# Batching small TensorE work in the decoder step: prompt index dots packed several to a PSUM bank, full-array head-norm matmuls, sample logits issued in pairs

A Trainium2 kernel in raw Bass, reviewed for correctness before it was run.

## The reference

~~~python
import math
import jax, jax.numpy as jnp
from jax import lax
import numpy as np
D_MODEL = 2048
BATCH = 1
SEQ = 256
DEPTH = 2
DEC_BATCH = 8
DEC_SEQ = 1
PAST_LEN = 2048
PAGE_SIZE = 128
SSM_W = 1024
SSM_GROUP = 16
SSM_GROUPS = SSM_W // SSM_GROUP
SSM_P = 64
DT_MIN = 0.001
DT_MAX = 0.1
N_HEADS = 8
N_KV_HEADS = 4
HEAD_DIM = 128
GQA_GROUP = N_HEADS // N_KV_HEADS
ATT_W = N_HEADS * HEAD_DIM
KV_W = N_KV_HEADS * HEAD_DIM
N_IDX_HEADS = 16
IDX_DIM = 64
IDX_SCALE = (IDX_DIM * N_IDX_HEADS) ** -0.5
TOPK_MAX = 256
Q_BLOCK = 128
ROPE_THETA = 10000.0
N_BRANCH = 2
BR_W = SSM_W
IN_SIZES = (SSM_W, ATT_W, KV_W, KV_W, N_IDX_HEADS * IDX_DIM, IDX_DIM, N_IDX_HEADS)
IN_COLS = SSM_W + ATT_W + 2 * KV_W + N_IDX_HEADS * IDX_DIM + IDX_DIM + N_IDX_HEADS + N_BRANCH * D_MODEL
D_FF = -(-8 * D_MODEL // (3 * 256)) * 256
EPS = 1e-6
kernel_name = "hybrid_s5_dsa_gated_decoder_step"
def rmsnorm(x, g):
    xf = x.astype(jnp.float32)
    y = xf * lax.rsqrt(jnp.mean(xf * xf, axis=-1, keepdims=True) + EPS)
    return (y * g.astype(jnp.float32)).astype(x.dtype)
def rope(x, pos):
    half = x.shape[-1] // 2
    freqs = ROPE_THETA ** (-jnp.arange(half, dtype=jnp.float32) / half)
    ang = pos.astype(jnp.float32)[:, None] * freqs[None, :]
    cos = jnp.cos(ang)[None, :, None, :]
    sin = jnp.sin(ang)[None, :, None, :]
    xf = x.astype(jnp.float32)
    x1, x2 = xf[..., :half], xf[..., half:]
    return jnp.concatenate([x1 * cos - x2 * sin, x2 * cos + x1 * sin], axis=-1).astype(x.dtype)
def s5_discretize(a_re, a_im, log_dt, b_re, b_im):
    dt = jnp.exp(log_dt.astype(jnp.float32))[:, None]
    lr, li = a_re.astype(jnp.float32), a_im.astype(jnp.float32)
    mag = jnp.exp(lr * dt)
    ab_re, ab_im = mag * jnp.cos(li * dt), mag * jnp.sin(li * dt)
    zr, zi = ab_re - 1.0, ab_im
    den = lr * lr + li * li
    fr = (zr * lr + zi * li) / den
    fi = (zi * lr - zr * li) / den
    br, bi = b_re.astype(jnp.float32), b_im.astype(jnp.float32)
    bb_re = fr[..., None] * br - fi[..., None] * bi
    bb_im = fr[..., None] * bi + fi[..., None] * br
    return ab_re, ab_im, bb_re, bb_im
def s5_combine(e1, e2):
    a1r, a1i, b1r, b1i = e1
    a2r, a2i, b2r, b2i = e2
    return (a2r * a1r - a2i * a1i, a2r * a1i + a2i * a1r,
            a2r * b1r - a2i * b1i + b2r, a2r * b1i + a2i * b1r + b2i)
def s5_scan(u, h0_re, h0_im, a_re, a_im, log_dt, b_re, b_im, c_re, c_im, d):
    nb, s = u.shape[0], u.shape[1]
    uf = u.astype(jnp.float32).reshape(nb, s, SSM_GROUPS, SSM_GROUP)
    ab_re, ab_im, bb_re, bb_im = s5_discretize(a_re, a_im, log_dt, b_re, b_im)
    bu_re = jnp.einsum('bsgw,gpw->bsgp', uf, bb_re)
    bu_im = jnp.einsum('bsgw,gpw->bsgp', uf, bb_im)
    h0r, h0i = h0_re.astype(jnp.float32), h0_im.astype(jnp.float32)
    bu_re = bu_re.at[:, 0].add(ab_re * h0r - ab_im * h0i)
    bu_im = bu_im.at[:, 0].add(ab_re * h0i + ab_im * h0r)
    aa_re = jnp.broadcast_to(ab_re, bu_re.shape)
    aa_im = jnp.broadcast_to(ab_im, bu_im.shape)
    _, _, h_re, h_im = lax.associative_scan(s5_combine, (aa_re, aa_im, bu_re, bu_im), axis=1)
    y = (jnp.einsum('bsgp,gwp->bsgw', h_re, c_re.astype(jnp.float32))
         - jnp.einsum('bsgp,gwp->bsgw', h_im, c_im.astype(jnp.float32)))
    y = y.reshape(nb, s, SSM_W) + d.astype(jnp.float32) * u.astype(jnp.float32)
    return y.astype(u.dtype), h_re[:, -1], h_im[:, -1]
def sparse_attend(q, q_idx, w_idx, q_pos, k_idx_all, gather_kv):
    nb, t = q.shape[0], q.shape[1]
    n_keys = k_idx_all.shape[1]
    topk = min(TOPK_MAX, n_keys // 4)
    dots = jnp.einsum('bthd,bsd->bths', q_idx.astype(jnp.float32), k_idx_all.astype(jnp.float32))
    score = jnp.einsum('bth,bths->bts', w_idx.astype(jnp.float32), jax.nn.relu(dots)) * IDX_SCALE
    admissible = jnp.arange(n_keys)[None, :] <= q_pos[:, None]
    score = jnp.where(admissible[None], score, -jnp.inf)
    top_val, top_idx = lax.top_k(score, topk)
    valid = jnp.isfinite(top_val)
    k_sel, v_sel = gather_kv(top_idx)
    qg = q.reshape(nb, t, N_KV_HEADS, GQA_GROUP, HEAD_DIM).astype(jnp.float32)
    logits = jnp.einsum('btkgd,btnkd->btkgn', qg, k_sel.astype(jnp.float32)) * (HEAD_DIM ** -0.5)
    logits = jnp.where(valid[:, :, None, None, :], logits, -jnp.inf)
    p = jax.nn.softmax(logits, axis=-1)
    o = jnp.einsum('btkgn,btnkd->btkgd', p, v_sel.astype(jnp.float32))
    return o.reshape(nb, t, ATT_W).astype(q.dtype)
def attend_prompt(q, k, v, q_idx, k_idx, w_idx, pos):
    nb, s = q.shape[0], q.shape[1]
    n_blocks = s // Q_BLOCK
    bidx = jnp.arange(nb)[:, None, None]
    def gather(idx):
        return k[bidx, idx], v[bidx, idx]
    def to_blocks(a):
        return jnp.moveaxis(a.reshape((nb, n_blocks, Q_BLOCK) + a.shape[2:]), 1, 0)
    def one_block(args):
        qb, qib, wb, pb = args
        return sparse_attend(qb, qib, wb, pb, k_idx, gather)
    out = lax.map(one_block, (to_blocks(q), to_blocks(q_idx), to_blocks(w_idx), pos.reshape(n_blocks, Q_BLOCK)))
    return jnp.moveaxis(out, 0, 1).reshape(nb, s, ATT_W)
def make_sample_attend(cache_k_l, cache_v_l, cache_kidx_l, page_table):
    def attend(q, k_new, v_new, q_idx, k_idx_new, w_idx, pos):
        nb, t = q.shape[0], q.shape[1]
        past = page_table.shape[1] * PAGE_SIZE
        kidx_past = cache_kidx_l[page_table].reshape(nb, past, IDX_DIM)
        k_idx_all = jnp.concatenate([kidx_past.astype(k_idx_new.dtype), k_idx_new], axis=1)
        bidx = jnp.arange(nb)[:, None, None]
        def gather(idx):
            in_past = (idx < past)[..., None, None]
            pidx = jnp.minimum(idx, past - 1)
            phys = page_table[bidx, pidx // PAGE_SIZE]
            off = pidx % PAGE_SIZE
            nidx = jnp.clip(idx - past, 0, t - 1)
            ks = jnp.where(in_past, cache_k_l[phys, off].astype(k_new.dtype), k_new[bidx, nidx])
            vs = jnp.where(in_past, cache_v_l[phys, off].astype(v_new.dtype), v_new[bidx, nidx])
            return ks, vs
        return sparse_attend(q, q_idx, w_idx, pos, k_idx_all, gather)
    return attend
def trunk_layer(x, pos, h0_re, h0_im, attend, norm_mix, w_in, q_norm, k_norm,
                a_re, a_im, log_dt, b_re, b_im, c_re, c_im, d, w_glu, w_branch, w_out,
                norm_ffn, w_ffn_up, w_ffn_down):
    nb, s = x.shape[0], x.shape[1]
    xn = rmsnorm(x, norm_mix)
    proj = xn @ w_in
    u, q, k, v, qi, ki, wi, gl = jnp.split(proj, np.cumsum(IN_SIZES).tolist(), axis=-1)
    q = rope(rmsnorm(q.reshape(nb, s, N_HEADS, HEAD_DIM), q_norm), pos)
    k = rope(rmsnorm(k.reshape(nb, s, N_KV_HEADS, HEAD_DIM), k_norm), pos)
    v = v.reshape(nb, s, N_KV_HEADS, HEAD_DIM)
    qi = rope(qi.reshape(nb, s, N_IDX_HEADS, IDX_DIM), pos)
    ki = rope(ki.reshape(nb, s, 1, IDX_DIM), pos)[:, :, 0]
    y_att = attend(q, k, v, qi, ki, wi, pos)
    y_ssm, h_re, h_im = s5_scan(u, h0_re, h0_im, a_re, a_im, log_dt, b_re, b_im, c_re, c_im, d)
    y_ssm = jax.nn.gelu(y_ssm)
    y_ssm = y_ssm * jax.nn.sigmoid(y_ssm @ w_glu)
    gates = jax.nn.sigmoid(gl.astype(jnp.float32)).reshape(nb, s, N_BRANCH, D_MODEL)
    merged = gates[:, :, 0] * (y_ssm @ w_branch[0]) + gates[:, :, 1] * (y_att @ w_branch[1])
    x = x + merged.astype(x.dtype) @ w_out
    hn = rmsnorm(x, norm_ffn)
    gate, up = jnp.split(hn @ w_ffn_up, 2, axis=-1)
    x = x + (jax.nn.silu(gate) * up) @ w_ffn_down
    return x, k, v, ki, h_re, h_im
def setup_inputs(seed: int = 0) -> dict:
    key = jax.random.key(seed)
    ks = jax.random.split(key, 32)
    n_pages = PAST_LEN // PAGE_SIZE
    n_used = DEC_BATCH * n_pages
    n_pool = n_used + max(1, n_used // 4)
    f32 = jnp.float32
    def nrm(k, shape, scale=1.0):
        return jax.random.normal(k, shape, f32) * scale
    page_table = jax.random.permutation(ks[7], n_pool)[:n_used].reshape(DEC_BATCH, n_pages).astype(jnp.int32)
    a_im_base = math.pi * jnp.arange(SSM_P, dtype=f32)
    return {
        "x_prompt": nrm(ks[0], (BATCH, SEQ, D_MODEL)),
        "x_sample": nrm(ks[1], (DEC_BATCH, DEC_SEQ, D_MODEL)),
        "cache_k": nrm(ks[2], (DEPTH, n_pool, PAGE_SIZE, N_KV_HEADS, HEAD_DIM)),
        "cache_v": nrm(ks[3], (DEPTH, n_pool, PAGE_SIZE, N_KV_HEADS, HEAD_DIM)),
        "cache_kidx": nrm(ks[4], (DEPTH, n_pool, PAGE_SIZE, IDX_DIM)),
        "state_ssm_re": nrm(ks[5], (DEPTH, DEC_BATCH, SSM_GROUPS, SSM_P), 0.1),
        "state_ssm_im": nrm(ks[6], (DEPTH, DEC_BATCH, SSM_GROUPS, SSM_P), 0.1),
        "page_table": page_table,
        "norm_mix": 1.0 + nrm(ks[8], (DEPTH, D_MODEL), 0.02),
        "w_in": nrm(ks[9], (DEPTH, D_MODEL, IN_COLS), D_MODEL ** -0.5),
        "q_norm": 1.0 + nrm(ks[10], (DEPTH, HEAD_DIM), 0.02),
        "k_norm": 1.0 + nrm(ks[11], (DEPTH, HEAD_DIM), 0.02),
        "ssm_a_re": -0.5 + nrm(ks[12], (DEPTH, SSM_GROUPS, SSM_P), 0.01),
        "ssm_a_im": a_im_base + nrm(ks[13], (DEPTH, SSM_GROUPS, SSM_P), 0.01),
        "ssm_log_dt": jax.random.uniform(ks[14], (DEPTH, SSM_GROUPS), f32, math.log(DT_MIN), math.log(DT_MAX)),
        "ssm_b_re": nrm(ks[15], (DEPTH, SSM_GROUPS, SSM_P, SSM_GROUP), (2 * SSM_GROUP) ** -0.5),
        "ssm_b_im": nrm(ks[16], (DEPTH, SSM_GROUPS, SSM_P, SSM_GROUP), (2 * SSM_GROUP) ** -0.5),
        "ssm_c_re": nrm(ks[17], (DEPTH, SSM_GROUPS, SSM_GROUP, SSM_P), SSM_P ** -0.5),
        "ssm_c_im": nrm(ks[18], (DEPTH, SSM_GROUPS, SSM_GROUP, SSM_P), SSM_P ** -0.5),
        "ssm_d": nrm(ks[19], (DEPTH, SSM_W)),
        "w_glu": nrm(ks[20], (DEPTH, SSM_W, SSM_W), SSM_W ** -0.5),
        "w_branch": nrm(ks[21], (DEPTH, N_BRANCH, BR_W, D_MODEL), BR_W ** -0.5),
        "w_out": nrm(ks[22], (DEPTH, D_MODEL, D_MODEL), D_MODEL ** -0.5),
        "norm_ffn": 1.0 + nrm(ks[23], (DEPTH, D_MODEL), 0.02),
        "w_ffn_up": nrm(ks[24], (DEPTH, D_MODEL, 2 * D_FF), D_MODEL ** -0.5),
        "w_ffn_down": nrm(ks[25], (DEPTH, D_FF, D_MODEL), D_FF ** -0.5),
    }
def reference(x_prompt, x_sample, cache_k, cache_v, cache_kidx, state_ssm_re, state_ssm_im, page_table,
              norm_mix, w_in, q_norm, k_norm, ssm_a_re, ssm_a_im, ssm_log_dt, ssm_b_re, ssm_b_im,
              ssm_c_re, ssm_c_im, ssm_d, w_glu, w_branch, w_out, norm_ffn, w_ffn_up, w_ffn_down):
    nb = x_prompt.shape[0]
    pos_p = jnp.arange(x_prompt.shape[1], dtype=jnp.int32)
    pos_s = PAST_LEN + jnp.arange(x_sample.shape[1], dtype=jnp.int32)
    h_zero = jnp.zeros((nb, SSM_GROUPS, SSM_P), jnp.float32)
    xp, xs = x_prompt, x_sample
    kp_l, vp_l, kip_l, hrp_l, hip_l = [], [], [], [], []
    ks_l, vs_l, kis_l, hrs_l, his_l = [], [], [], [], []
    for l in range(DEPTH):
        lp = (norm_mix[l], w_in[l], q_norm[l], k_norm[l], ssm_a_re[l], ssm_a_im[l], ssm_log_dt[l],
              ssm_b_re[l], ssm_b_im[l], ssm_c_re[l], ssm_c_im[l], ssm_d[l], w_glu[l], w_branch[l],
              w_out[l], norm_ffn[l], w_ffn_up[l], w_ffn_down[l])
        xp, kp, vp, kip, hrp, hip = trunk_layer(xp, pos_p, h_zero, h_zero, attend_prompt, *lp)
        attend_s = make_sample_attend(cache_k[l], cache_v[l], cache_kidx[l], page_table)
        xs, kss, vss, kis, hrs, his = trunk_layer(xs, pos_s, state_ssm_re[l], state_ssm_im[l], attend_s, *lp)
        kp_l.append(kp); vp_l.append(vp); kip_l.append(kip); hrp_l.append(hrp); hip_l.append(hip)
        ks_l.append(kss); vs_l.append(vss); kis_l.append(kis); hrs_l.append(hrs); his_l.append(his)
    return (xp, xs,
            jnp.stack(kp_l), jnp.stack(vp_l), jnp.stack(kip_l), jnp.stack(hrp_l), jnp.stack(hip_l),
            jnp.stack(ks_l), jnp.stack(vs_l), jnp.stack(kis_l), jnp.stack(hrs_l), jnp.stack(his_l))
_drawn_inputs = setup_inputs
def setup_inputs(seed=0):
    import zlib
    import numpy as np
    out = dict(_drawn_inputs(seed))
    spreads = {}
    factors = {'q_norm': 8.0, 'k_norm': 2.804, 'ssm_a_re': 4.375}
    for name, (base, spread) in spreads.items():
        noise = np.random.default_rng([zlib.crc32(name.encode()), seed]).standard_normal(out[name].shape)
        drawn = base * np.exp(spread * noise) if base else spread * noise
        out[name] = __import__('jax').numpy.asarray(drawn.astype(out[name].dtype))
    for name, factor in factors.items():
        out[name] = (out[name] * factor).astype(out[name].dtype)
    return out
~~~

## The kernel before

This version passed the check below.

Parts that the change does not touch are left out, as marked.

~~~python
from contextlib import ExitStack
import concourse.bass as bass
from concourse import mybir
F32 = mybir.dt.float32
F32R = mybir.dt.float32r
I32 = mybir.dt.int32
U32 = mybir.dt.uint32
ACT = mybir.ActivationFunctionType
ALU = mybir.AluOpType
AX = mybir.AxisListType
P = 128
DEPTH = 2
DM = 2048
SEQ = 256
NS = 8
T = SEQ + NS
TP = 320
PAST = 2048
PAGE = 128
NPAGES = PAST // PAGE
POOL = 160
NH, NKV, HD = 8, 4, 128
NIH, ID = 16, 64
DFF = 5632
TOPK_S = 256
TOPK_P = 64
NHK = NH + NKV
NT = DM // P
FF = DFF // P
ST = 32
HALF = ST // 2
CH = 16
NC = SEQ // CH
EPS = 1e-6
IDX_SCALE = float((ID * NIH) ** -0.5)
ATT_SCALE = float(HD ** -0.5)
NEG = -3.0e38
BIG = 1.0e30
QI, KI, U, K, Q, V, GL = 1, 9, 10, 18, 22, 30, 34
NPROJ = 34
NIN = 66
SEQ_GLU, SEQ_BR, SEQ_OUT, SEQ_UP = 66, 74, 106, 122
UN_GLU, UN_BR, UN_OUT, UN_FFN = 132, 140, 172, 204
G_GLU, G_BR0, G_BR1, G_OUT, G_END = 132, 140, 156, 172, 204
LATE = {92: 0, 93: 1, 94: 0, 95: 1, 96: 2, 97: 3, 98: 0, 99: 2, 100: 3, 101: 0, 102: 2, 103: 3, 104: 0, 105: 2}
BESIDE = {59: 2, 60: 0, 63: 1, 65: 2, 66: 0, 69: 1, 71: 2, 72: 0, 75: 1, 77: 2, 78: 0, 81: 1, 83: 2, 84: 0, 87: 2}
ADDED = [60, 63, 66, 69, 72, 75, 78, 81, 84, 87]
SPLIT = [*range(10, 56), 59, 65, 71, 77, 83, *LATE, *range(G_GLU, G_END)]
X_AT = 112
TURN_AT = (140, 142, 144, 146, 148, 149, 150, 151)
KT8 = 8 * P
KT11 = 11 * P
HF = FF // 2
UPU, DNU = 4 * HF, 2 * NT
PHASES = ((True, UPU, KT8, 0, 0, SEQ_UP), (False, DNU, KT11, 0, UPU, SEQ_UP + 2 * HF),
          (True, UPU, KT8, 1, UPU + DNU, SEQ_UP + 2 * HF + NT), (False, DNU, KT11, 1, 2 * UPU + DNU, SEQ_UP + 4 * HF + NT))
AHEAD = 3
NCONST = 4 * P + 4 * T + P + NS + P + NS + 2 * P + NS + 2 + TOPK_S + 2
# ... lines 59 to 90 left out
def build(nc, d, o):
    with ExitStack() as ctx:
        def sb(name, shape, dt=F32):
            return ctx.enter_context(nc.sbuf_tensor(name, shape, dt))
# ... lines 95 to 102 left out
        def sb(name, shape, dt=F32):
            return early.enter_context(nc.sbuf_tensor(name, shape, dt))
# ... lines 105 to 135 left out
        def inp(name, shape, dt=F32R):
            return inner.enter_context(nc.sbuf_tensor(name, shape, dt))
# ... lines 138 to 149 left out
        def mid(name, shape, dt=F32R):
            return middle.enter_context(nc.sbuf_tensor(name, shape, dt))
# ... lines 152 to 176 left out
        def late(name, shape, dt=F32R):
            return ctx.enter_context(nc.sbuf_tensor(name, shape, dt))
# ... lines 179 to 238 left out
        NK = P + 1
# ... lines 240 to 247 left out
        new_in = cut[0:NS, 10:11]
        sel_col = cut[:, 12:15]
        new_prob, new_prob_t = powers[:, 776:784], powers[0:NS, 784:784 + P]
        pp = proj[:, V:V + 4, :].rearrange("p a t -> p (a t)")
        prob = pp[:, 0:512].rearrange("p (b n) -> p b n", b=2)
        probt = pp[:, 512:1024].rearrange("p (b n) -> p b n", b=2)
        xg = arena[:, 48 * T:64 * T].rearrange("p (k t) -> p k t", t=T)
        sum_sq = rs[:, 1, :]
        sq = tmp[:, 0:2 * T].rearrange("p (b t) -> p b t", b=2)
        th = tmp[:, 2 * T:4 * T].rearrange("p (b t) -> p b t", b=2)
        new_keys = cc[0:NS, 0, 0:16, :].rearrange("p s n -> p (s n)")
        new_values = rs[0:NS].rearrange("p b t -> p (b t)")[:, 0:NKV * HD]
        sprobs = tmp[:, 0:TOPK_S + 1]
        rows_out = tmp[:, 384:512]
        pw = tmp[:, 0:1024]
        one_hot = rs[:, 1, 0:2 * NHK]
        def steps_first(a):
            return a.rearrange("p (j c) -> p j c", j=CH)
        def by_step(a):
            return a.rearrange("p (c j) -> p j c", j=CH)
        def chunks_first(a):
            return a.rearrange("p (c j) -> p c j", j=CH)
        def by_chunk(a):
            return a.rearrange("p (j c) -> p c j", j=CH)
        HIGH_AT = (0, KT8, 8 * T, 8 * T + KT8)
        late_high = (whb[:, :, 0:KT8 // 2], whv[:], *(
            whq[:, KT8 * j:KT8 * j + KT8].rearrange("p (c n) -> p c n", c=2) for j in range(2)))
        def unit_w(u):
            if u in LATE:
                raw, low = (a[:, u % 6, :].rearrange("p (c n) -> p c n", c=2) for a in (ring, wlow))
                return raw, late_high[LATE[u]], low
            if BESIDE.get(u) == 2:
                raw, low = (a[:, u % 6, :].rearrange("p (c n) -> p c n", c=2) for a in (ring, wlow))
                return raw, late_high[0], low
            at = HIGH_AT[2 + BESIDE[u] if u in BESIDE else u % 4]
            return ring[:, u % 6, :], (wih if u < G_GLU else wmh)[:, at:at + KT8], wlow[:, u % 6, :]
        def weight(a, u, k):
            return a[:, k // 4, k % 4 * P:k % 4 * P + P] if u in LATE or BESIDE.get(u) == 2 else a[:, k * P:(k + 1) * P]
        def high_free(u):
            if u in LATE:
                return max((n + 1 for n in LATE if n < u and LATE[n] == LATE[u]), default=ADDED[-1] + 1)
            if u in BESIDE:
                return max((n + 1 for n in BESIDE if n < u and BESIDE[n] == BESIDE[u]), default=56)
            if u < 14:
                return 0
            if G_GLU <= u < G_GLU + 4:
                return G_GLU - 1 if u < G_GLU + 2 else G_GLU
            return u - 3
        def highs_by(u):
            return sum(n <= u for n in SPLIT)
        def lows_by(u):
            return sum(n <= u for n in SPLIT)
        main = [ctx.enter_context(nc.psum_tensor(f"main{i}", [P, 512], F32)) for i in range(4)]
        side = [ctx.enter_context(nc.psum_tensor(f"side{i}", [P, 512], F32)) for i in range(4)]
        consts_in = ctx.enter_context(nc.semaphore("consts_in"))
        consts_rest = ctx.enter_context(nc.semaphore("consts_rest"))
        gn_in = ctx.enter_context(nc.semaphore("gn_in"))
        u_in = [ctx.enter_context(nc.semaphore(f"unit_weights_in{i}")) for i in range(6)]
        kidx_in = [ctx.enter_context(nc.semaphore(f"kidx_in{i}")) for i in range(2)]
        kg_in = [ctx.enter_context(nc.semaphore(f"kg_in{i}")) for i in range(NS)]
        vg_in = [ctx.enter_context(nc.semaphore(f"vg_in{i}")) for i in range(NS)]
        low_added = [ctx.enter_context(nc.semaphore(f"low_added{i}")) for i in range(2)]
        cleared = []
        def sem(name):
            s = ctx.enter_context(nc.semaphore(name))
            cleared.append(s.num)
            return s
        x_out = ctx.enter_context(nc.semaphore("x_out"))
# ... lines 316 to 373 left out
        with nc.Block() as block:
# ... lines 375 to 400 left out
            def _(act):
                act.dma_start(gn[:], d["gn"][0]).then_inc(gn_in, 16)
                act.dma_start(tables, d["tables"]).then_inc(tables_in, 16)
                for p in range(4):
                    act.wait_ge(x_part[p], 16)
                    nc.scalar.activation(first_sq[:, 4 * p:4 * p + 4, :], x[:, 4 * p:4 * p + 4, :], ACT.Square).then_inc(sq_ready, 1)
                    if p >= 2:
                        act.wait_ge(gn_in, 16)
                        for k in range(4 + 2 * p, 6 + 2 * p):
                            nc.scalar.activation(xg[:, k, :], x[:, k, :], ACT.Copy, scale=gn[:, 0, k:k + 1]).then_inc(x_gained_act, 1)
                act.wait_ge(sq_ready, 4)
                nc.scalar.activation(small[:, 6:7], first_sq[:, 0, 0:1], ACT.Sqrt)
# ... lines 413 to 451 left out
        for layer in range(DEPTH):
            with nc.Block() as block:
# ... lines 454 to 461 left out
                def _(sp):
# ... lines 463 to 485 left out
                    sp.wait_ge(iroped, 9)
                    sp.dma_start(o["kidx"][layer], proj[0:ID, KI, :]).then_inc(stored, 16)
                    sp.wait_ge(qroped, 12)
                    sp.dma_start(o["k"][layer], proj[:, K:K + 4, 0:SEQ]).then_inc(stored, 16)
# ... lines 490 to 529 left out
                def _(pe):
# ... lines 531 to 560 left out
                    def w_in_blocks(first, count):
                        for f in range(first, first + count):
                            for c in range(2):
                                w_in_unit(f, c)
                    def w_in_piece(f, k0, n):
                        c = k0 // 8
                        unit_part(2 * f + c, f, c, xn, xh, xl, k0 % 8, n, c == 0, c == 1)
# ... lines 568 to 588 left out
                    for t in range(9):
# ... lines 590 to 592 left out
                        if t >= 2:
                            pe.wait_ge(irot_used, t - 1)
                        mm(side[2 + t % 2][:, 0:T], rot64, proj[:, QI + t, :], start=True, stop=True).then_inc(irot_ready, 1)
                        if t % 2 == 1:
                            w_in_piece(U + 4, t // 2 * 4, 4)
                    pe.wait_ge(proj_copied, 10)
                    pe.wait_ge(s5_copied, 3)
                    for b in range(2):
                        nc.tensor.transpose(side[0][:, b * NIH:(b + 1) * NIH], proj[ID:ID + NIH, KI, b * P:(b + 1) * P], ident[ID:ID + NIH, ID:ID + NIH])
                    mm(side[0][:, 32:40], spread, proj[ID:ID + NIH, KI, SEQ:T], start=True, stop=True).then_inc(wt_ready, 1)
                    w_in_blocks(U + 5, 3)
                    pe.wait_ge(qb_ready, 1)
# ... lines 605 to 618 left out
                            pe.wait_ge(wq_copied, 2)
                        pe.wait_ge(dots_relu, c + 1)
                        for q in range(4 if c < 4 else 1):
                            page = 4 * c + q if c < 4 else NPAGES - 1
                            at = P - NS - NS * page
                            out = side[3][:, 0:P] if c < 4 else side[3][:, P:NK]
                            m = mm(out, wide_ws[:, at:at + P], rdots[:, c % 2, q * P:(q + 1) * P] if c < 4 else rdots[:, 0, 0:1],
                                   start=c == 4 or page == 0, stop=c == 4 or page == NPAGES - 1)
                        m.then_inc(sc_ready, 1)
                    sample_dots(0)
                    sample_dots(1)
                    sample_scores(0)
                    sample_scores(1)
                    for u in range(2 * NIH):
                        b, h = divmod(u, NIH)
                        r = ID * (h % 2)
                        if u >= 2 and u % 2 == 0:
                            pe.wait_ge(pi_relu, u)
                        mm(side[u % 2][:, 0:(b + 1) * P], proj[r:r + ID, QI + h // 2, b * P:(b + 1) * P],
                           proj[r:r + ID, 0 if r else KI, 0:(b + 1) * P], start=True, stop=True).then_inc(pi_dots, 1)
                        if u % 2 == 1:
                            w_in_piece(K + u // 8, u // 2 % 4 * 4, 4)
                    pe.wait_ge(pi_relu, 32)
                    w_in_blocks(K + 4, 4)
                    sample_dots(2)
                    for c in range(3, 5):
                        sample_dots(c)
                        sample_scores(c - 1)
                    sample_scores(4)
                    def s5_in(half, block, share):
                        for v in range(2 * HALF):
                            c, q = v // 4 % 2, v % 4
                            f, r = 4 * half + v // 8, 32 * q
                            if v >= 4 and q == 0:
                                pe.wait_ge(bu_copied, 32 * half + v)
                            mm(side[q][:, 0:T], bbt[r:r + 32, c, f, :], proj[r:r + 32, U + f, :],
                               start=True, stop=True).then_inc(bu_ready, 1)
# ... lines 656 to 661 left out
                    def s5_out(half):
                        pe.wait_ge(scan_done, half + 1)
                        for fl in range(4):
# ... lines 665 to 670 left out
                            m.then_inc(y_ready, 1)
                    pe.wait_ge(pi_relu, 32)
                    pe.wait_ge(sc_copied, 1)
                    pe.wait_ge(proj_copied, 18)
# ... lines 675 to 694 left out
                    fill(1)
                    pe.wait_ge(pick_step, 3)
                    def spread_rows(h):
                        for g in range(3):
                            n = min(3, NS - 3 * g)
                            if h == 1:
                                pe.wait_ge(spread_used, g + 1)
                            mm(side[1 + g][:, 0:n * (NK + 1)], rank_of[:, h * P:(h + 1) * P],
                               per_seq[:, 3 * g:3 * g + n, :].rearrange("p b n -> p (b n)"), start=True, stop=True).then_inc(spread_ready, 1)
                        fill(1)
                    def sum_heads(first, last):
                        for t in range(first, last + 1):
                            if t == 0:
                                pe.wait_ge(one_hot_made, 1)
                            pe.wait_ge(qsq_ready, t + 1)
                            mm(side[0][0:NHK, 0:T], one_hot[:, NHK - 1 - t:2 * NHK - 1 - t], sq[:, t % 2, :],
                               start=t == 0, stop=t == NHK - 1).then_inc(qsum_ready, 1)
                    spread_rows(0)
                    sum_heads(0, 5)
                    spread_rows(1)
                    sum_heads(6, 8)
                    fill(1)
                    sum_heads(9, NHK - 1)
                    fill(2)
                    pe.wait_ge(spread_used, 6)
                    for t in range(NHK):
                        if t == 0:
                            pe.wait_ge(qinv_ready, 1)
                        if t >= 4:
                            pe.wait_ge(qnormed, t - 3)
                        mm(side[t % 4][:, 0:T], ident[0:NHK, t:t + 1].to_broadcast([NHK, P]), rs[0:NHK, 0, :],
                           start=True, stop=True).then_inc(qinv_spread, 1)
                        if t in (5, NHK - 1):
                            fill(1)
                    pe.wait_ge(qnormed, NHK)
                    pe.wait_ge(cneg, 1)
                    s5_out(0)
                    pe.wait_ge(y_added, 4)
                    s5_in(1, 50, 6)
                    pe.wait_ge(bu_copied, 64)
                    pe.wait_ge(proj_copied, 34)
                    for b in range(2):
                        for g in range(NKV):
                            m = nc.tensor.transpose(side[2 + b][:, g * HD:(g + 1) * HD], proj[:, V + g, b * P:(b + 1) * P], ident)
                        m.then_inc(vt_ready, 1)
                    w_in_blocks(53, 1)
# ... lines 741 to 798 left out
                    def turn_keys(b):
                        pe.wait_ge(kg_in[b], layer * 32 + 32)
                        for j in range(2):
# ... lines 802 to 808 left out
                            m.then_inc(kt_ready, 1)
                    def sample_logits(b):
                        pe.wait_ge(kt_copied, 2 * b + 2)
                        if b == 0:
                            pe.wait_ge(q_spread, 1)
                            for kv in range(NKV):
                                mm(side[2][32 * kv:32 * kv + 32, 0:TOPK_S + 1], row_seq[:, 32 * kv:32 * kv + 32], hide, start=True, stop=False)
                            for n in range(NS):
                                for kv in range(NKV):
                                    mm(side[2][32 * kv:32 * kv + 16, TOPK_S:TOPK_S + 1], q_own[:, kv, 16 * n:16 * n + 16],
                                       proj[:, K + kv, SEQ + n:SEQ + n + 1], start=False, stop=False)
                        for kv in range(NKV):
                            m = mm(side[2][32 * kv:32 * kv + 16, 0:TOPK_S], q_own[:, kv, 16 * b:16 * b + 16],
                                   ktr[:, b % 2, TOPK_S * kv:TOPK_S * (kv + 1)], start=False, stop=b == NS - 1)
                        m.then_inc(sl_ready, 1)
                    for u in range(G_BR0, G_BR1 - 4):
                        if u in TURN_AT:
                            b = TURN_AT.index(u)
                            turn_keys(b)
                            if b >= 1:
                                sample_logits(b - 1)
                        branch_unit(u)
                    sample_logits(NS - 1)
                    branch_unit(G_BR1 - 4)
                    pe.wait_ge(sprob, 1)
                    for h in range(2):
                        m = nc.tensor.transpose(side[0][:, h * P:(h + 1) * P], sprobs[:, h * P:(h + 1) * P], ident)
                    m.then_inc(spt_ready, 1)
                    pe.wait_ge(sprob, 2)
                    nc.tensor.transpose(side[3][0:NS, 0:P], new_prob, ident).then_inc(spt_ready, 1)
                    branch_unit(G_BR1 - 3)
                    pe.wait_ge(spt_copied, 2)
                    for kv in range(NKV):
                        mm(side[1][32 * kv:32 * kv + 32, 0:HD], new_prob_t[:, 32 * kv:32 * kv + 32], new_values[:, kv * HD:(kv + 1) * HD],
                           start=True, stop=False)
                    for b in range(NS):
                        pe.wait_ge(vg_in[b], layer * 32 + 32)
                        for h in range(2):
# ... lines 847 to 851 left out
                    pe.wait_ge(so_rows, 1)
                    nc.tensor.transpose(side[3][:, P:2 * P], rows_out, ident).then_inc(so_turned, 1)
                    branch_unit(G_BR1 - 1)
                    pe.wait_ge(at_low_ready, 1)
# ... lines 856 to 901 left out
                def _(act):
# ... lines 903 to 906 left out
                    def highs_to(last):
                        nonlocal next_high
                        while next_high <= last:
# ... lines 910 to 917 left out
                            if u in ADDED:
                                af(high, raw, ACT.Copy)
                                af(low, raw, ACT.Copy, scale=-1.0).then_inc(less_high, 1)
                            else:
                                af(high, raw, ACT.Copy).then_inc(unit_high, 1)
# ... lines 923 to 938 left out
                    def evac_gates(first, count):
                        for f in range(first, first + count):
                            highs_to(min(2 * f + 5, ADDED[-1]))
                            act.wait_ge(units, 2 * f + 2)
                            af(gates[:, (f - GL + 16) % 32, :], main[f % 4][:, 0:T], ACT.Tanh, scale=0.5).then_inc(bank_free[f % 4], 1)
                    def load_root():
                        af(small[:, 6:7], small[:, 7:8], ACT.Sqrt)
                    act.wait_ge(sq_used, 1)
                    af(rs[:, 0, :], side[3][:, 0:T], ACT.Sqrt, bias=small[:, 7:8], scale=1.0 / DM).then_inc(std_ready, 1)
                    if layer:
                        act.wait_ge(x_out, 64 * layer)
# ... lines 950 to 972 left out
                    act.wait_ge(wt_ready, 1)
                    af(wq[:].rearrange("p b h -> p (b h)"), side[0][:, 0:32], ACT.Copy, scale=IDX_SCALE).then_inc(wq_copied, 1)
                    act.wait_ge(ws_ready, 1)
                    act.sem_inc(wq_copied, 1)
                    evac_u(U + 4, 4)
                    def sample_index(c):
                        n = 512 if c < 4 else 1
                        act.wait_ge(dots_ready, c + 1)
                        if c >= 2:
                            act.wait_ge(sc_ready, c - 1)
                        af(rdots[:, c % 2, 0:n], side[1 + c % 2][:, 0:n], ACT.Relu).then_inc(dots_relu, 1)
                    sample_index(0)
                    sample_index(1)
                    for u in range(2 * NIH):
                        n = (u // NIH + 1) * P
                        act.wait_ge(pi_dots, u + 1)
                        if u >= 2:
                            act.wait_ge(pi_acc, u - 1)
                        af(irel[:, u % 2, 0:n], side[u % 2][:, 0:n], ACT.Relu).then_inc(pi_relu, 1)
                        if u % 4 == 0:
                            highs_to(39 + u // 4)
                        if u % 8 == 1 and u > 8:
                            evac_one(K + u // 8 - 1, 0)
                    evac_one(K + 3)
                    act.drain().then_inc(proj_copied, 4)
                    evac_proj(K + 4, 4)
                    for c in range(2, 5):
                        sample_index(c)
                    act.wait_ge(sc_ready, 5)
                    af(score, side[3][:, 0:NK], ACT.Copy, scale=IDX_SCALE).then_inc(sc_copied, 1)
                    def coefficients(half):
                        tiles = slice(HALF * half, HALF * half + HALF)
                        for near in (True, False):
                            table = step_coef[half] if near else far_coef[:]
                            for kind in range(2):
                                power = apow[:, kind, :, tiles] if near else far_pow[:, :, kind, tiles]
                                for c in range(2):
                                    af(table[:, :, kind, c:ST:2], power, ACT.Copy, scale=-1.0 if kind and c else 1.0).then_inc(s5_copied, 1)
                    def bu(half):
                        for v in range(2 * HALF):
# ... lines 1013 to 1031 left out
                    for t in range(NHK):
                        if t >= 2:
                            act.wait_ge(qsum_ready, t - 1)
                        if t < 1:
                            act.wait_ge(proj_copied, 34)
                        af(sq[:, t % 2, :], proj[:, K + t, :], ACT.Square).then_inc(qsq_ready, 1)
                        if t == 1:
                            highs_to(94)
                        if t == 5:
                            evac_gates(46, 1)
                            highs_to(95)
                        if t == 10:
                            act.wait_ge(gix_ready, 1)
                            highs_to(96)
                        if t == 11:
                            highs_to(97)
                            evac_gates(47, 1)
                    load_root()
                    act.wait_ge(qsum_ready, NHK)
                    af(rs[0:NHK, 0, :], side[0][0:NHK, 0:T], ACT.Sqrt, bias=small[0:NHK, 7:8], scale=1.0 / HD).then_inc(qstd_ready, 1)
                    highs_to(98)
                    highs_to(99)
                    evac_gates(48, 1)
                    highs_to(100)
                    evac_gates(49, 1)
                    highs_to(101)
                    act.wait_ge(y_ready, 4)
                    highs_to(102)
                    bu(1)
                    for b in range(2):
                        act.wait_ge(vt_ready, b + 1)
                        af(vnat[:, b, :], side[2 + b][:, :], ACT.Copy).then_inc(v_copied, 1)
                    act.wait_ge(units, 106)
                    coefficients(1)
                    evac_gates(50, 4)
# ... lines 1067 to 1075 left out
                    for u in range(2 * NH + 2):
                        if u < 2 * NH:
# ... lines 1078 to 1081 left out
                            af(prob[:, u % 2, 0:n], prob[:, u % 2, 0:n], ACT.Exp, bias=small[:, u % 2:u % 2 + 1], scale=-1.0,
                               accum_out=small[:, 2 + u % 2:3 + u % 2]).then_inc(pa_exp, 1)
                        if 1 <= u <= 2 * NH:
                            w = u - 1
# ... lines 1086 to 1101 left out
                    def gelu(half):
                        for f in range(4 * half, 4 * half + 4):
                            act.wait_ge(y_added, f + 1)
                            af(chunks_first(proj[:, QI + f, 0:SEQ]), by_chunk(proj[:, U + f, 0:SEQ]), ACT.Gelu_apprx_tanh)
                            af(proj[:, QI + f, SEQ:T], proj[:, U + f, SEQ:T], ACT.Gelu_apprx_tanh).then_inc(gelu_done, 1)
                    gelu(0)
                    gelu(1)
                    act.wait_ge(y_ready, 8)
                    act.wait_ge(gelu_done, 8)
                    for half in range(2):
                        f = slice(4 * half, 4 * half + 4)
                        af(yh[:, f, :], proj[:, QI + 4 * half:QI + 4 * half + 4, :], ACT.Copy).then_inc(y_high_ready, 1)
                    highs_to(G_GLU + 1)
                    evac_gates(65, 1)
                    highs_to(G_GLU + 2)
                    for m in range(8):
                        highs_to(G_GLU + m + 3)
                        act.wait_ge(units, UN_GLU + m + 1)
                        if m >= 2:
                            act.wait_ge(glu_done, m - 1)
                        af(th[:, m % 2, :], main[(SEQ_GLU + m) % 4][:, 0:T], ACT.Tanh, scale=0.5).then_inc(glu_tanh, 1)
                        act.wait_ge(glu_tanh, m + 1)
                        act.sem_inc(bank_free[(SEQ_GLU + m) % 4], 1)
                        act.wait_ge(glu_done, m + 1)
                        af(glh[:, m, :], proj[:, QI + m, :], ACT.Copy).then_inc(glu_high_ready, 1)
                    act.wait_ge(kvn_out, 32)
                    for u in range(G_BR0, G_BR1 - 4):
# ... lines 1129 to 1137 left out
                    af(sprobs, side[2][:, 0:TOPK_S + 1], ACT.Exp, bias=small[:, 4:5], scale=ATT_SCALE,
                       accum_out=small[:, 5:6]).then_inc(sexp, 1)
                    highs_to(G_BR1 - 1)
                    act.wait_ge(pa_oc, 2 * NH)
# ... lines 1142 to 1152 left out
                    def finish(i, s, up, half, n0, seq0):
                        if not up and half == 1 and s % 2 == 1 and layer < DEPTH - 1:
# ... lines 1155 to 1157 left out
                            act.wait_ge(resid, 2 * NT + k + 1)
                            af(sum_sq if k == 0 else sq[:, k % 2, :], x[:, k, :], ACT.Square).then_inc(sq_ready, 1)
                        if not up or s % 4 != 1:
                            return
# ... lines 1162 to 1171 left out
                    for k in range(NT):
# ... lines 1173 to 1176 left out
                        if k == 0:
                            act.wait_ge(xn_ready, NT)
                        af(sum_sq if k == 0 else sq[:, k % 2, :], x[:, k, :], ACT.Square).then_inc(sq_ready, 1)
                    high(0, 2, KT8)
                    act.wait_ge(sq_used, 2)
                    act.wait_ge(xn_ready, NT)
                    af(rs[:, 0, :], side[3][:, 0:T], ACT.Sqrt, bias=small[:, 7:8], scale=1.0 / DM).then_inc(std_ready, 1)
                    ffn_steps(act, high, finish, load_root if layer < DEPTH - 1 else None)
                @block.vector
                def _(dve):
# ... lines 1187 to 1219 left out
                    D = [disc[:, j, :] for j in range(20)]
                    tt(D[2], lr, D[0], ALU.mult).then_inc(angle_ready, 1)
                    st.link(tt(D[7], li, D[0], ALU.mult))
                    MAGIC = 12582912.0
                    TWO_PI = 6.283185307179586
                    C1, C2 = 6.28125, TWO_PI - 6.28125
                    LIM = 3.1415925
# ... lines 1227 to 1308 left out
                    dve.wait_ge(iroped, 9)
                    v.tensor_copy(proj[ID:P, 0, :], proj[0:ID, KI, :]).then_inc(iroped, 1)
                    lows_to(31)
                    dve.wait_ge(wt_ready, 1)
# ... lines 1313 to 1324 left out
                    for u in range(2 * NIH):
                        b, h = divmod(u, NIH)
                        n, at = (b + 1) * P, b * P
                        dve.wait_ge(pi_relu, u + 1)
                        if u == 0:
                            dve.wait_ge(wq_copied, 1)
                        acc = iacc[:, at:at + n]
                        if h == 0:
                            tsc(acc, irel[:, u % 2, 0:n], wq[:, b, h:h + 1], None, ALU.mult).then_inc(pi_acc, 1)
                        else:
                            dve.wait_ge(pi_acc, u)
                            stt(acc, irel[:, u % 2, 0:n], wq[:, b, h:h + 1], acc, ALU.mult, ALU.add).then_inc(pi_acc, 1)
                        if u % 4 == 2:
                            lows_to(39 + u // 4)
                    for b in range(2):
# ... lines 1340 to 1350 left out
                        st.link(tt(bias[:, at:at + n], acc, work, ALU.is_equal))
                        tsc(bias[:, at:at + n], bias[:, at:at + n], -BIG, None, ALU.mult).then_inc(pi_done, 1)
                    def count_at(values, bound):
                        tsc(counted, values, bound, 0.0, ALU.is_ge, ALU.add, accum_out=n_over_r[:, 0:1]).then_inc(count_ready, 1)
# ... lines 1355 to 1374 left out
                    def pick():
# ... lines 1376 to 1384 left out
                        st.link(tt(above, above, equal, ALU.add))
                        v.tensor_tensor_scan(prefix, ones[:, 0:1].to_broadcast([P, NK]), above, 0.0, ALU.mult, ALU.add).then_inc(pick_step, 1)
                        dve.wait_ge(pick_step, 2)
                        lows_to(92)
# ... lines 1389 to 1450 left out
                            stt(proj[:, U + f, :], proj[:, U + f, :], dsk[:, f:f + 1], side[f % 4][:, 0:T], ALU.mult, ALU.add)\
                                .then_inc(y_added, 1)
                    lows_to(53)
                    dve.wait_ge(sc_copied, 1)
                    st.link(tsc(score[:, P:NK], score[:, P:NK], new_keep, new_pad, ALU.mult, ALU.add))
                    lows_to(55)
                    dve.wait_ge(bu_copied, 32)
                    count_at(score, 0.0)
                    scan(0, bisect)
                    dve.wait_ge(hs_saved, 1)
                    dve.sem_inc(scan_done, 1)
                    st.link(v.memset(one_hot, 0.0))
                    v.memset(one_hot[:, NHK - 1:NHK], 1.0).then_inc(one_hot_made, 1)
                    pick()
                    dve.wait_ge(qstd_ready, 1)
                    v.reciprocal(rs[0:NHK, 0, :], rs[0:NHK, 0, :]).then_inc(qinv_ready, 1)
                    lows_to(98)
                    for t in range(12):
                        if t == 6:
                            lows_to(99)
                        dve.wait_ge(qinv_spread, t + 1)
                        g = gqk[:, 0:1] if t >= 4 else gqk[:, 1:2]
                        stt(proj[:, K + t, :], proj[:, K + t, :], g, side[t % 4][:, 0:T], ALU.mult, ALU.mult).then_inc(qnormed, 1)
                    lows_to(100)
                    skip(0)
                    lows_to(101)
                    dve.wait_ge(qnormed, NHK)
                    for t in range(12):
                        tile, buf = proj[:, K + t, :], th[:, t % 2, :]
                        if t >= 2:
                            dve.wait_ge(qroped, t - 1)
# ... lines 1482 to 1487 left out
                    def masked(u):
# ... lines 1489 to 1493 left out
                        v.tensor_tensor_reduce(prob[:, u % 2, 0:n], side[u % 2][:, 0:n], bias[:, at:at + n], -ATT_SCALE, -NEG,
                                               ALU.add, ALU.min, small[:, u % 2:u % 2 + 1]).then_inc(pa_masked, 1)
                    def normed(u):
                        dve.wait_ge(pa_exp, u + 1)
                        s = small[:, 2 + u % 2:3 + u % 2]
                        v.reciprocal(s, s).then_inc(pa_inv, 1)
                    def attend(n):
                        u = n // 2
# ... lines 1502 to 1520 left out
                    for m in range(8):
                        lows_to(G_GLU + m + 3)
                        dve.wait_ge(glu_tanh, m + 1)
                        stt(proj[:, QI + m, :], th[:, m % 2, :], 1.0, proj[:, QI + m, :], ALU.add, ALU.mult).then_inc(glu_done, 1)
                        dve.wait_ge(glu_high_ready, m + 1)
                        tt(gll[:, m, :], proj[:, QI + m, :], glh[:, m, :].bitcast(F32), ALU.subtract).then_inc(glu_low_ready, 1)
                    def merge_low(m):
                        dve.wait_ge(sum_high, m + 1)
# ... lines 1529 to 1560 left out
                    st.link(v.tensor_reduce(small[:, 6:7], side[2][:, 0:TOPK_S + 1], AX.X, ALU.max))
                    tsc(small[:, 4:5], small[:, 6:7], -ATT_SCALE, None, ALU.mult).then_inc(smax_ready, 1)
                    dve.wait_ge(sexp, 1)
                    st.link(v.reciprocal(small[:, 6:7], small[:, 5:6]))
                    tsc(sprobs, sprobs, small[:, 6:7], None, ALU.mult).then_inc(sprob, 1)
                    dve.wait_ge(sprob, 1)
                    tsc(new_prob, seq_row, sprobs[:, TOPK_S:TOPK_S + 1], None, ALU.mult).then_inc(sprob, 1)
# ... lines 1568 to 1599 left out
                    def add_square(k):
                        dve.wait_ge(sq_ready, k + 1)
                        if k >= 2:
                            dve.wait_ge(sq_added, k - 1)
                        tt(sum_sq, sum_sq, sq[:, k % 2, :], ALU.add).then_inc(sq_added, 1)
                    for k in range(NT):
                        lows_to(min(G_OUT + 2 * k + 4, G_END - 1))
# ... lines 1607 to 1735 left out
def rope_tables(np, half, copies):
# ... lines 1737 to 1746 left out
    return np.tile(cos, (2 * copies, 1)), np.tile(sin, (2 * copies, 1)), rot
def kernel(**inputs):
# ... lines 1749 to 1784 left out
    spread[ID:ID + NIH] = np.tile(np.eye(NIH, dtype=f32), (1, NS))
# ... lines 1786 to 1797 left out
    consts = np.concatenate([np.eye(P, dtype=f32), np.ones((P, P), f32), rot128, rot64, cosq, sinq, cosi, sini, spread, own,
                             row_seq, seq_row, same_seq, before_seq, is_seq, new_key, np.tile(pick, (P, 1)), rank], axis=1)
# ... lines 1800 to 1814 left out
    for name, a in arrays.items():
        a = np.ascontiguousarray(a)
        feeds["in_" + name] = a
        d[name] = nc.dram_tensor("in_" + name, a.shape, mybir.dt.from_np(a.dtype), kind="ExternalInput").ap()
    def out(name, shape):
        return nc.dram_tensor("out_" + name, shape, F32, kind="ExternalOutput").ap()
# ... lines 1821 to 1836 left out
~~~

## The change

The change cuts the number of times TensorE alternates between partial-array matmuls and full 128-row weight work. The 64-row index dots of the prompt are issued eight at a time for the first block and four at a time for the second, packed side by side along the columns of `side[0]` and `side[1]`, with the `w_in` pieces following as one batch. The head-norm sums and their broadcast use all 128 rows and columns by widening `one_hot` and using the whole of `ident` and `rs[:, 0, :]`. Sample logits are issued two sequences at a time, after every second key turn.

~~~diff
--- before.py
+++ after.py
@@ -259,9 +259,9 @@
         new_values = rs[0:NS].rearrange("p b t -> p (b t)")[:, 0:NKV * HD]
         sprobs = tmp[:, 0:TOPK_S + 1]
         rows_out = tmp[:, 384:512]
         pw = tmp[:, 0:1024]
-        one_hot = rs[:, 1, 0:2 * NHK]
+        one_hot = rs[:, 1, 0:NHK + P]
         def steps_first(a):
             return a.rearrange("p (j c) -> p j c", j=CH)
         def by_step(a):
             return a.rearrange("p (c j) -> p j c", j=CH)
@@ -282,8 +282,12 @@
             at = HIGH_AT[2 + BESIDE[u] if u in BESIDE else u % 4]
             return ring[:, u % 6, :], (wih if u < G_GLU else wmh)[:, at:at + KT8], wlow[:, u % 6, :]
         def weight(a, u, k):
             return a[:, k // 4, k % 4 * P:k % 4 * P + P] if u in LATE or BESIDE.get(u) == 2 else a[:, k * P:(k + 1) * P]
+        def index_row(u):
+            return 8 >> u // NIH
+        def index_place(u):
+            return u % index_row(u) // 2 * (u // NIH + 1) * P
         def high_free(u):
             if u in LATE:
                 return max((n + 1 for n in LATE if n < u and LATE[n] == LATE[u]), default=ADDED[-1] + 1)
             if u in BESIDE:
@@ -630,15 +634,17 @@
                     sample_scores(0)
                     sample_scores(1)
                     for u in range(2 * NIH):
                         b, h = divmod(u, NIH)
-                        r = ID * (h % 2)
-                        if u >= 2 and u % 2 == 0:
+                        r, row = ID * (h % 2), index_row(u)
+                        at = index_place(u)
+                        if u and u % row == 0:
                             pe.wait_ge(pi_relu, u)
-                        mm(side[u % 2][:, 0:(b + 1) * P], proj[r:r + ID, QI + h // 2, b * P:(b + 1) * P],
+                        mm(side[u % 2][:, at:at + (b + 1) * P], proj[r:r + ID, QI + h // 2, b * P:(b + 1) * P],
                            proj[r:r + ID, 0 if r else KI, 0:(b + 1) * P], start=True, stop=True).then_inc(pi_dots, 1)
-                        if u % 2 == 1:
-                            w_in_piece(K + u // 8, u // 2 % 4 * 4, 4)
+                        if u % row == row - 1:
+                            for j in range((u + 1 - row) // 2, (u + 1) // 2):
+                                w_in_piece(K + j // 4, j % 4 * 4, 4)
                     pe.wait_ge(pi_relu, 32)
                     w_in_blocks(K + 4, 4)
                     sample_dots(2)
                     for c in range(3, 5):
@@ -706,9 +712,9 @@
                         for t in range(first, last + 1):
                             if t == 0:
                                 pe.wait_ge(one_hot_made, 1)
                             pe.wait_ge(qsq_ready, t + 1)
-                            mm(side[0][0:NHK, 0:T], one_hot[:, NHK - 1 - t:2 * NHK - 1 - t], sq[:, t % 2, :],
+                            mm(side[0][:, 0:T], one_hot[:, NHK - 1 - t:NHK - 1 - t + P], sq[:, t % 2, :],
                                start=t == 0, stop=t == NHK - 1).then_inc(qsum_ready, 1)
                     spread_rows(0)
                     sum_heads(0, 5)
                     spread_rows(1)
@@ -721,9 +727,9 @@
                         if t == 0:
                             pe.wait_ge(qinv_ready, 1)
                         if t >= 4:
                             pe.wait_ge(qnormed, t - 3)
-                        mm(side[t % 4][:, 0:T], ident[0:NHK, t:t + 1].to_broadcast([NHK, P]), rs[0:NHK, 0, :],
+                        mm(side[t % 4][:, 0:T], ident[:, t:t + 1].to_broadcast([P, P]), rs[:, 0, :],
                            start=True, stop=True).then_inc(qinv_spread, 1)
                         if t in (5, NHK - 1):
                             fill(1)
                     pe.wait_ge(qnormed, NHK)
@@ -824,11 +830,13 @@
                     for u in range(G_BR0, G_BR1 - 4):
                         if u in TURN_AT:
                             b = TURN_AT.index(u)
                             turn_keys(b)
-                            if b >= 1:
+                            if b and b % 2 == 0:
+                                sample_logits(b - 2)
                                 sample_logits(b - 1)
                         branch_unit(u)
+                    sample_logits(NS - 2)
                     sample_logits(NS - 1)
                     branch_unit(G_BR1 - 4)
                     pe.wait_ge(sprob, 1)
                     for h in range(2):
@@ -987,9 +995,9 @@
                         n = (u // NIH + 1) * P
                         act.wait_ge(pi_dots, u + 1)
                         if u >= 2:
                             act.wait_ge(pi_acc, u - 1)
-                        af(irel[:, u % 2, 0:n], side[u % 2][:, 0:n], ACT.Relu).then_inc(pi_relu, 1)
+                        af(irel[:, u % 2, 0:n], side[u % 2][:, index_place(u):index_place(u) + n], ACT.Relu).then_inc(pi_relu, 1)
                         if u % 4 == 0:
                             highs_to(39 + u // 4)
                         if u % 8 == 1 and u > 8:
                             evac_one(K + u // 8 - 1, 0)
@@ -1047,9 +1055,9 @@
                             highs_to(97)
                             evac_gates(47, 1)
                     load_root()
                     act.wait_ge(qsum_ready, NHK)
-                    af(rs[0:NHK, 0, :], side[0][0:NHK, 0:T], ACT.Sqrt, bias=small[0:NHK, 7:8], scale=1.0 / HD).then_inc(qstd_ready, 1)
+                    af(rs[:, 0, :], side[0][:, 0:T], ACT.Sqrt, bias=small[:, 7:8], scale=1.0 / HD).then_inc(qstd_ready, 1)
                     highs_to(98)
                     highs_to(99)
                     evac_gates(48, 1)
                     highs_to(100)
@@ -1462,9 +1470,9 @@
                     st.link(v.memset(one_hot, 0.0))
                     v.memset(one_hot[:, NHK - 1:NHK], 1.0).then_inc(one_hot_made, 1)
                     pick()
                     dve.wait_ge(qstd_ready, 1)
-                    v.reciprocal(rs[0:NHK, 0, :], rs[0:NHK, 0, :]).then_inc(qinv_ready, 1)
+                    v.reciprocal(rs[:, 0, :], rs[:, 0, :]).then_inc(qinv_ready, 1)
                     lows_to(98)
                     for t in range(12):
                         if t == 6:
                             lows_to(99)
~~~

## The check

The check is the build for the chip, then a run in the instruction-level simulator with its race detector on. The run must end, and the outputs must be finite and agree with the reference within bounds. The ways it can end:

A. it passes
B. a data race: two accesses to the same memory (SBUF, PSUM or DRAM) that nothing orders, a PSUM bank conflict among them
C. a semaphore race: a wait that different increments can meet, or an increment or clear that is not ordered with a wait and can change what the wait sees
D. deadlock or hang: instructions wait on each other for ever, whether the build finds the cycle, the simulator stops, or the run times out
E. NaN or inf turns up in an output or on the way
F. wrong values: finite, but they differ from the reference by more than the check allows
G. a read of memory that was never written or still holds another tile's data, or an access out of bounds
H. the build refuses the kernel: no space, an operand or instruction that the hardware rules do not allow, or a check of the builder such as low-precision accumulation
I. the chip stops the program with an error

## The review, before the run

**Prompt index dots (riskiest).** `8 >> u // NIH` parses as `8 >> (u // 16)`, so a row is 8 units for block 0 and 4 for block 1.
- Block 0 places are 0,0,128,128,256,256,384,384 with width 128. Block 1 places are 0,0,256,256 with width 256. All stay within 512 columns.
- By address, reuse is safe. `if u and u % row == 0: pe.wait_ge(pi_relu, u)` lets PE overwrite a place only after the whole previous row has been read.

By bank it is not safe. The bank is still `side[u % 2]`, and ACT still starts on `act.wait_ge(pi_dots, u + 1)`.
- After unit 0, ACT may read `side[0][:, 0:128]`. PE has no wait before units 1 to 7, so units 2, 4 and 6 write `side[0][:, 128:512]` during or around that read.
- `side[1]` has the same pattern with units 1, 3, 5 and 7. In block 1, unit 18 writes `side[0][:, 256:512]` while ACT reads unit 16.
- Within a row, neither `pi_dots` nor `pi_relu` orders read u against write u+2. M is 128, so both accesses cover all four quadrants.
- The old code waited for `pi_relu >= u` before each pair. Each bank then had one writer and one reader in turn.

The Trainium skill's PSUM page says that two engines on one bank and quadrant collide even at disjoint columns, and that software must guard by bank. Overlap is near certain: a 128-column ACT read costs a few hundred ns and PE has no wait before units 1 to 7. This place deserves the least trust. ACT would have to wait for the whole row, or consecutive rows would have to use different banks.

**`w_in` pieces.** j runs 0–3, 4–7, then 8–9, 10–11, 12–13, 14–15, the same 16 pieces in the same order. Unit 36 + j//2 needs its high and low parts.
- ACT's `highs_to(39)` at u=0 and DVE's `lows_to(39)` at u=2 cover units 36–39.
- ACT's `highs_to(40)` at u=4 needs unit 36 finished. PE reaches it after u=7 with no wait on ACT's later units.
- `highs_to(42)` at u=12 needs unit 38, issued after u=15, and PE's last `pi_relu` wait before that is `pi_relu >= 8`.
- `highs_to(44)` at u=20 needs unit 40, issued after u=19. No cycle.
- `evac_one` at u=9, 17 and 25 needs 38, 40 and 42 units. All are issued by then.

**Head norms.** The slice `NHK-1-t : NHK-1-t+P` stays within 140 columns and puts the 1 in its column t, output row t.
- Rows 12–127 of `side[0]` get exact zeros. The square root gives sqrt(EPS) and the reciprocal about 1000, so zeros of `ident` times that add nothing. No NaN arises.
- `rs[:, 1]` has T=264 columns, so the wider `one_hot` fits. Its full memset comes before `one_hot_made`.
- The `qstd_ready`, `qinv_ready` and `qinv_spread` chain still orders `rs` and `side[0]`. `spread_rows` uses banks 1–3. Unshown aliases of `rs` rows 12+ are a small risk.

**Sample logits.** The order is turns 0,1,2, logits 0,1, turns 3,4, logits 2,3, turns 5,6, logits 4,5, turn 7, logits 6,7.
- `ktr[:, b % 2]` for b=2 needs logits 0, which now directly follows turn 2 on PE and needs only `kt_copied >= 2` and `q_spread >= 1`.
- b=3 needs logits 1, already issued. b=7 needs logits 5, issued at turn 6.
- `sl_ready` still totals 8 in order, and `stop` stays on b=7. The turn code is partly unshown, but no cycle appears.

**Written bits.** Each index dot is a lone `start=True, stop=True` matmul. Clearing the bank's bits loses no partial sum.

A 0.17, B 0.73, C 0.01, D 0.04, E 0.01, F 0.02, G 0.01, H 0.01, I 0.00

Forecast: B

## The result

The version failed with a data race.

~~~text
PsumBankConflict: PSUM bank conflict (core 0): Activation READ(side0) and the earlier PE WRITE(side0) both use PSUM bank 4, partitions 0-31, and nothing orders them: the earlier instruction is PE instruction #740 and engine Activation is only synchronized with PE instructions through #734. Two engines may not access one 2048-byte PSUM bank within the same 32-partition quadrant at the same time, reads included and whether or not their bytes overlap (here partitions 0-127 on PE and 0-127 on Activation): the bank is one single-ported RAM per partition and the hardware does not arbitrate. On trn2 the NEFF runs to completion and NRT reports TRAINIUM_NC_ERROR_TYPE_PSUM_COLLISION (NRT_EXEC_COMPLETED_WITH_ERR, code 1004), a colliding read can return corrupted data and a colliding Activation or DVE write is mostly dropped; measured for every pairing of a PE write, an Activation read or write and a DVE read or write in one block, clean across quadrants and across banks. Order the two with a semaphore wait, or put them on different banks. (neuron-cc's scheduler fences such pairs, in a pass concourse does not run; Tile serializes the accesses to each PSUM bank.)
Prior Instruction I-1685 :  PE Matmult out=[dt.float32@side0_set+384:[[512, 128], [1, 128]]] in=[dt.float32@proj_set+2376:[[8976, 64], [1, 128]], dt.float32@proj_set+1056:[[8976, 64], [1, 128]]] start_tensor_calc=True stop_tensor_calc=True tile_size=(64, 128) tile_position=(0, 0)  update:S[pi_dots]++1
Current Instruction I-8130 : ACT Activation wait:S[pi_dots]>=1 out=[dt.float32@arena_set+14336:[[16896, 128], [1, 128]]] in=[dt.float32@side0_set:[[512, 128], [1, 128]], 0, 1, 0] func=ActivationFunctionType.Relu  update:S[pi_relu]++1
~~~

## The repair

A later version passed the same check. Against the failing version:

~~~diff
--- before.py
+++ after.py
@@ -987,19 +987,19 @@
                         n = 512 if c < 4 else 1
                         act.wait_ge(dots_ready, c + 1)
                         if c >= 2:
                             act.wait_ge(sc_ready, c - 1)
                         af(rdots[:, c % 2, 0:n], side[1 + c % 2][:, 0:n], ACT.Relu).then_inc(dots_relu, 1)
                     sample_index(0)
                     sample_index(1)
                     for u in range(2 * NIH):
                         n = (u // NIH + 1) * P
-                        act.wait_ge(pi_dots, u + 1)
+                        act.wait_ge(pi_dots, u - u % index_row(u) + index_row(u))
                         if u >= 2:
                             act.wait_ge(pi_acc, u - 1)
                         af(irel[:, u % 2, 0:n], side[u % 2][:, index_place(u):index_place(u) + n], ACT.Relu).then_inc(pi_relu, 1)
                         if u % 4 == 0:
                             highs_to(39 + u // 4)
                         if u % 8 == 1 and u > 8:
                             evac_one(K + u // 8 - 1, 0)
                     evac_one(K + 3)
                     act.drain().then_inc(proj_copied, 4)
~~~

## Why

The change packs several index dots into one bank, but ACT still starts reading after the first of them.

PE's side of the loop:
- `mm(side[u % 2][:, at:at + (b + 1) * P], ...)` puts units 0, 2, 4 and 6 into `side[0]` at columns 0, 128, 256 and 384. Units 1, 3, 5 and 7 go into `side[1]`.
- The only wait is `if u and u % row == 0: pe.wait_ge(pi_relu, u)`. With `row` equal to 8 in block 0, nothing stops PE between unit 0 and unit 7.

ACT's side at u = 0:
- `act.wait_ge(pi_dots, u + 1)` asks for one increment, and unit 0 supplies it.
- ACT then reads `side[0][:, 0:128]`.

The message matches this by count. The ACT instruction waits for `pi_dots` at 1 and reads `side0_set` at offset 0, so it is trip 0. The PE instruction writes `side0_set+384`, 128 columns wide, from a 64-row tile at `tile_position=(0, 0)`. That is unit 6: `at` is 6 // 2 * 128 = 384 and `r` is 0. ACT is synchronized through #734 and the write is #740. Unit 0 is #734, and the six dots that follow end at #740.

The bytes are disjoint, but both accesses lie in bank 4 and cover partitions 0–127. The conflict rule goes by bank and quadrant, so disjoint columns do not help.

Units 2 and 4 are equally unordered with that read, and `side[1]` has the same exposure. So has block 1, for example unit 18's write against the read of unit 16. The message names only unit 6, and the run stopped there.

Before the change PE waited for `pi_relu` to reach u before every pair after the first. Each bank held one dot, which ACT read before the next write, so the per-unit ACT wait was enough. The change widened the group on PE's side and left ACT's wait at one unit.

The repair is one line: `act.wait_ge(pi_dots, u - u % index_row(u) + index_row(u))`.
- Trips 0–7 wait for 8 and trips 8–15 wait for 16.
- Trips 16–19 wait for 20, and so on up to 32 for trips 28–31.

ACT reads no dot of a row until PE has finished every dot of that row. PE starts the next row only after `pi_relu` shows every read of this row done. Each bank is therefore written for a whole row and then read for a whole row, with a semaphore at both turns. This cures the ordering itself and does not merely silence the checker.

It adds no cycle. After the wait at a row's start, PE waits on nothing from ACT until the row's last dot, so once a row has started its increments arrive. The passing run agrees.

The wider `one_hot`, the full-array head norms, the paired `sample_logits` and the regrouped `w_in_piece` calls are untouched by the repair, and the later version passed with them in place. They did not cause the failure. The evidence does not show what the stricter wait costs in time.

## On a chip

It can do harm on a chip too: the Trainium skill's PSUM page reports that a TensorE write and a ScalarE read overlapping in one bank and quadrant raise `PSUM_COLLISION` even at disjoint columns, and that the colliding read mostly returns wrong data. How often unit 0's read would really coincide with a later dot was not measured for this kernel; no chip run is shown.

## The review in hindsight

The review was right. The deciding step was to separate the two kinds of safety: "By address, reuse is safe", then "By bank it is not safe", because `act.wait_ge(pi_dots, u + 1)` still covers one unit while PE runs a whole row without a wait. It named units 2, 4 and 6 against the read of unit 0; the tool reported the last of these.

One of its two suggested remedies is wrong. It wrote that "ACT would have to wait for the whole row, or consecutive rows would have to use different banks". The first is the repair. The second alone would not help: units 0, 2, 4 and 6 belong to the same row and share `side[0]`, so the race lies inside a row. Moving the next row elsewhere leaves unit 2's write unordered with unit 0's read.

The claim that overlap is "near certain" rests on estimated durations and was not needed. The missing order alone decides the check.

## What to carry to other kernels

When several small matmul outputs are packed into one PSUM bank, check order by bank and quadrant; disjoint columns do not prevent a conflict. If the producer's wait is widened from one item to a group, the consumer's wait must be widened to cover every write of that group to the bank and quadrants it reads, because a per-item wait lets it read while the producer is still filling them. Write out both waits for the first group: the consumer's first read must follow the last write to that bank and those quadrants, and the next group's first write there must follow the last read.
